# A change to a kernel

A Trainium2 kernel in raw Bass. Each change is traced through the code before it is run; then its result is given, and at the end why.

## The inputs

From the reference program:

~~~python
D_MODEL = 1024
BATCH = 1
SEQ = 512
DEPTH = 2
CHUNK = 64
N_EVEN = (DEPTH + 1) // 2
N_ODD = DEPTH // 2
EPS = 1e-6
POOL_WIDTH = D_MODEL // 2
POOL_WINDOWS = (2, 4, 8, 16)
POOL_N_GROUPS = len(POOL_WINDOWS)
POOL_GROUP = POOL_WIDTH // POOL_N_GROUPS
ATT_HEAD_DIM = 64
ATT_HEADS = (D_MODEL // 2) // ATT_HEAD_DIM
ATT_WIDTH = ATT_HEADS * ATT_HEAD_DIM
ATT_PREV_CHUNKS = 8
REL_CLIP = 256
MIX_IN = POOL_WIDTH + 3 * ATT_WIDTH
MIX_OUT = POOL_WIDTH + ATT_WIDTH
SSM_EXPAND = 2
SSM_D_INNER = SSM_EXPAND * D_MODEL
SSM_HEAD_DIM = 64
SSM_HEADS = SSM_D_INNER // SSM_HEAD_DIM
SSM_GROUPS = 8
SSM_HEADS_PER_GROUP = SSM_HEADS // SSM_GROUPS
SSM_D_STATE = 128
SSM_D_CONV = 4
SSM_CONV_DIM = SSM_D_INNER + 2 * SSM_GROUPS * SSM_D_STATE
SSM_IN = SSM_D_INNER + SSM_CONV_DIM + SSM_HEADS
DT_MIN = 0.001
DT_MAX = 0.1
MOE_GROUPS = 4
MOE_EXPERTS_PER_GROUP = 8
MOE_EXPERTS = MOE_GROUPS * MOE_EXPERTS_PER_GROUP
MOE_TOP_K = 2
MOE_D_FF = D_MODEL // 8
N_EVEN_2 = (DEPTH + 1) // 2
def setup_inputs(seed=0):
    out = dict(first_inputs(seed))
    for name, value in second_inputs(seed + 1).items():
        if name != "x":
            out[name + "_2"] = value
    return out
def setup_inputs(seed=0):
    import zlib
    import numpy as np
    out = dict(_drawn_inputs(seed))
    spreads = {}
    factors = {'pool_scale': 3.438,
     'rel_bias': 4.537,
     'ssm_conv_b': 5.634,
     'ssm_norm_w': 2.728,
     'moe_b_group': 6.864,
     'moe_b_expert': 6.677,
     'ev_q_norm_2': 8.0,
     'ev_k_norm_2': 8.0,
     'ev_v_norm_2': 3.865,
     'od_a_re_2': 64.0,
     'od_log_dt_2': 18.171,
     'od_b_re_2': 29.136,
     'od_b_im_2': 28.168,
     'od_c_re_2': 29.672,
     'od_c_im_2': 29.168,
     'ffn_conv_b_2': 3.437,
     'od_a_im_2': 6.325}
    for name, (base, spread) in spreads.items():
        noise = np.random.default_rng([zlib.crc32(name.encode()), seed]).standard_normal(out[name].shape)
        drawn = base * np.exp(spread * noise) if base else spread * noise
        out[name] = __import__('jax').numpy.asarray(drawn.astype(out[name].dtype))
    for name, factor in factors.items():
        out[name] = (out[name] * factor).astype(out[name].dtype)
    return out
~~~

## The kernel

This version passes the check below. Parts that the changes do not touch are left out, as marked.

~~~python
from contextlib import ExitStack
import concourse.bass as bass
from concourse import mybir
F32 = mybir.dt.float32
F32R = mybir.dt.float32r
I32 = mybir.dt.int32
ACT = mybir.ActivationFunctionType
ALU = mybir.AluOpType
AX = mybir.AxisListType
P = 128
SEQ = 512
D = 1024
KD = D // P
NT = SEQ // P
EPS = 1e-6
# ... lines 16 to 18 left out
HEADS = 8
HD = 64
REL_CLIP = 256
SSM_G = 8
SSM_H = 32
SSM_INNER = 2048
EXPERTS = 32
GROUPS = 4
EPG = 8
NO_ROW = 8192.0
SLOTS = -(-(EXPERTS + (2 * SEQ - EXPERTS) // P) // 4) * 4
FF = 2816
FB = FF // P
# ... lines 32 to 44 left out
class Plan:
    def __init__(self):
        self.unit, self.pair, self.bank = 0, 0, 0
        self.u, self.p, self.b = {}, {}, {}
    def step(self, name, units=0, pairs=0, banks=0):
        self.u[name], self.p[name], self.b[name] = self.unit, self.pair, self.bank
        self.unit += units
        self.pair += pairs
        self.bank += banks
def make_plan():
    plan = Plan()
# ... lines 56 to 64 stand in the diff
        plan.step(f"ple{layer}", units=6, pairs=8)
    norm(0)
    plan.step("ada", banks=2)
    plan.step("columns_rest", banks=5)
# ... lines 69 to 79 stand in the diff
    plan.step("ssmout", units=8, pairs=8)
    norm(3)
    moe(1)
    norm(4)
# ... lines 84 to 107 left out
class Engine:
# ... lines 109 to 113 left out
    def wait(self, sem, events=1):
        entry = self._entry(sem)
        entry[0] += events
        self.e.wait_ge(sem, entry[1] + entry[0])
# ... lines 118 to 120 left out
    def passed(self, sem, events):
        self._entry(sem)[0] += events
    def link(self, ins):
        ins.then_inc(self.chain, 1)
        self.wait(self.chain)
# ... lines 126 to 134 left out
        for sem, n in self.per.items():
# ... lines 136 to 148 left out
def column_vectors(t):
    rows = [
# ... lines 151 to 165 left out
    at, n = {}, 0
    for name, ap in rows:
        at[name] = n
        n += ap.shape[0]
    return rows, at, n
def bcast(ap, dim, n):
    shape = list(ap.shape)
    return ap.unsqueeze(dim).broadcast_to(shape[:dim] + [n] + shape[dim:])
def build(nc, t, out):
    plan = make_plan()
    ctx = ExitStack()
    def sem(name):
        return ctx.enter_context(nc.semaphore(name))
    def sb(name, shape, dt=F32, where=None):
        return (where or ctx).enter_context(nc.sbuf_tensor(name, shape, dt))
    X = sb("X", [P, KD, SEQ])
    HH = sb("HH", [P, KD, SEQ], F32R)
    r = ExitStack()
    HL = sb("HL", [P, KD, SEQ], F32R, r)
# ... lines 185 to 189 left out
    rows, col_at, n_cols = column_vectors(t)
    n_row_tiles = -(-n_cols // P)
    COLS = sb("COLS", [P, n_row_tiles * P])
    IDENT = sb("IDENT", [P, P])
    ONES = sb("ONES", [P, P])
# ... lines 195 to 200 left out
    MOD = sb("MOD", [P, 2 * 6 * KD])
    GAIN = sb("GAIN", [P, 4, KD])
    BOTH_GAIN = sb("BOTH_GAIN", [P, KD])
    SQ = sb("SQ", [P, 2, SEQ])
    RSTD = sb("RSTD", [P, SEQ])
    TMP = sb("TMP", [P, 2, SEQ])
    r = ExitStack()
    ROUTER_W = sb("ROUTER_W", [P, 2, KD, GROUPS + EXPERTS], F32, r)
    ROUTER_B = sb("ROUTER_B", [P, 2, GROUPS + EXPERTS], F32, r)
# ... lines 210 to 224 left out
    MX = sb("MX", [P, 2, 2, NT])
    TURN = sb("TURN", [P, 2])
    SUMS = sb("SUMS", [P, 2, NT])
# ... lines 228 to 234 left out
    GAP0 = sb("GAP0", [P, 40 * 256 - HEADS * SEQ - NT * D - n_row_tiles * P - 640], F32, r)
    ADA_A = sb("ADA_A", [P, 2, 2, D], F32, r)
# ... lines 237 to 243 stand in the diff
    STRIP_ = sb("STRIP_", [P, HEADS, SEQ], F32, r)
# ... lines 245 to 256 left out
    HTOK = sb("HTOK", [P, NT, D], F32, r2)
# ... lines 258 to 260 left out
    XG = sb("XG", [P, 2, D], F32, r)
    OG = sb("OG", [P, 2, D], F32, r)
    GH = sb("GH", [P, 2, KD, P], F32R, r)
    GL = sb("GL", [P, 2, KD, P], F32R, r)
# ... lines 265 to 269 left out
    ROUTER_WH = sb("ROUTER_WH", [P, KD, GROUPS + EXPERTS], F32R, r)
    ROUTER_WL = sb("ROUTER_WL", [P, KD, GROUPS + EXPERTS], F32R, r)
    LOGIT = sb("LOGIT", [P, NT, GROUPS + EXPERTS], F32, r)
# ... lines 273 to 361 left out
    S5_AT = sb("S5_AT", [P, S5_IDX], F32, r)
# ... lines 363 to 373 stand in the diff
    split_hi = sem("split_hi")
    split_ready = sem("split_ready")
    unit_done = sem("unit_done")
    evac = [sem("pair_evacuated0"), sem("pair_evacuated1")]
    bank_ready = sem("bank_ready")
# ... lines 379 to 384 stand in the diff
    ada_used, ada_added = sem("ada_used"), sem("ada_added")
    c_ready = sem("c_ready")
    sq_ready, sq_used, var_ready, root_ready = sem("sq_ready"), sem("sq_used"), sem("var_ready"), sem("root_ready")
    pre_ready, hi_ready, h_ready = sem("pre_ready"), sem("hi_ready"), sem("h_ready")
    norm_pre, norm_hi = sem("norm_pre"), sem("norm_hi")
    part_ready, part_used, total_ready = sem("part_ready"), sem("part_used"), sem("total_ready")
    h_released, cut_hi = sem("h_released"), sem("cut_hi")
    def take_bank(pe, b, turns=0):
        if b // 4 + (0 if isinstance(turns, int) else 1) > 0:
            pe.e.wait_ge(bank_free[b % 4], turns + b // 4)
        return BANK[b % 4]
    def full_bank(eng, b, turns=0):
        eng.e.wait_ge(bank_ready, turns * 4 + (b + 1))
        return BANK[b % 4]
    def take_pair(pe, p, turns=0):
        if p // 2 + (0 if isinstance(turns, int) else 1) > 0:
            pe.e.wait_ge(evac[p % 2], turns + p // 2)
        return PAIR[p % 2]
    def mm3(o, wh, wl, xh, xl, start, stop):
        nc.tensor.matmul(o, wh, xh, start=start, stop=False)
        nc.tensor.matmul(o, wh, xl, start=False, stop=False)
        return nc.tensor.matmul(o, wl, xh, start=False, stop=stop)
# ... lines 407 to 424 left out
    def last_unit(pe, u, pair):
        s = u % 2
        pe.e.wait_ge(split_ready, u + 1)
        for k in range(KD):
            for m in range(2):
                c = (k * 2 + m) * P
                ins = mm3(pair[:, m, :], WH[:, s, c:c + P], WL[:, s, c:c + P], HH[:, k, :], HL[:, k, :], k == 0, k == KD - 1)
            if k < KD - 1:
                ins.then_inc(h_released, 1)
        ins.then_inc(unit_done, 1)
# ... lines 435 to 437 left out
        for tt in range(NT):
# ... lines 439 to 449 left out
        at = (layer * 6 + c) * KD + k
        return MOD[:, at:at + 1]
    def col(name, i):
        at = col_at[name] + i
# ... lines 454 to 459 left out
        return ada_slot(n), len(others), others[-1] if others else None
# ... lines 461 to 467 stand in the diff
                return plan.b[name] + q - first
    def dve_ada(dve, first, last):
# ... lines 470 to 483 left out
    def pe_ada(pe, q, o=None):
        pe.e.wait_ge(ada_used, 4 * (q + 1))
        own = o is None
        if own:
            o = take_bank(pe, ada_bank(q))
        for m in range(KD):
            ins = nc.tensor.matmul(o[:, m:m + 1], ada_sum(q)[:, m * P:m * P + P], ONES[:, 0:1], start=True, stop=True)
        if own:
            ins.then_inc(bank_ready, 1)
        return ins
    def dve_ada_end(dve, q, o=None):
        done, value = ada_added, q - 5
        if o is None:
            b = ada_bank(q)
            o, done, value = full_bank(dve, b), bank_free[b % 4], b // 4 + 1
        at = col_at["ada_b"] + q * KD
        dve.e.tensor_tensor(MOD[:, q * KD:q * KD + KD], o[:, 0:KD], COLS[:, at:at + KD], ALU.add).then_inc(done, 1)
        dve.e.wait_ge(done, value)
        if q % 3 == 1:
            n = q // 3
            w = col_at[("norm1", "norm2")[n % 2]] + n // 2 * KD
            dve.link(dve.e.scalar_tensor_tensor(GAIN[:, n, :], MOD[:, q * KD:q * KD + KD], 1.0, COLS[:, w:w + KD],
                                                ALU.add, ALU.mult))
# ... lines 507 to 516 left out
    def block_unit(w, c0, rows=KD, row0=0):
# ... lines 518 to 529 left out
    def sp_load_all(engine):
# ... lines 531 to 578 left out
        def gate_unit(g):
            half = lambda a: (gates[:, a:a + 4, bass.ds(g, 1), :].rearrange("p k g n -> p k (g n)"),
# ... lines 581 to 590 left out
        for half in range(2):
# ... lines 592 to 605 left out
        pool, link = engine.e, engine.link
# ... lines 607 to 633 left out
        last = min(last, plan.unit)
# ... lines 635 to 666 left out
        for layer in range(2):
# ... lines 668 to 696 left out
    row_dmas, n_small = [0, 0], [0]
# ... lines 698 to 739 left out
    FINAL, PLAIN = 4, 8
    def pe_norm(pe, n):
        bank = take_bank(pe, plan.b[f"norm{n}"])
        for k in range(KD):
            pe.wait(sq_ready)
            ins = nc.tensor.matmul(bank[:], ONES[:], SQ[:, k % 2, :], start=k == 0, stop=k == KD - 1)
            if k < KD - 1:
                ins.then_inc(sq_used, 1)
        ins.then_inc(bank_ready, 1)
# ... lines 749 to 751 left out
    def act_norm_final(act):
        pairs = residual_pairs(FINAL)
# ... lines 754 to 771 left out
    def act_square(act, k):
        if k >= 2:
            act.wait(part_used)
        act.e.activation(SQ[:, k % 2, :], X[:, k, :], ACT.Square).then_inc(part_ready, 1)
        if k == KD - 1:
            act.passed(part_used, 1)
    def dve_sum(dve, k, parts):
        dve.wait(part_ready)
        if k == 1:
            dve.e.tensor_tensor(RSTD[:], parts[:, 0, :], parts[:, 1, :], ALU.add).then_inc(part_used, 2)
        elif k > 1:
            dve.wait(part_used, 2 if k == 2 else 1)
            dve.e.tensor_tensor(RSTD[:], RSTD[:], parts[:, k % 2, :], ALU.add).then_inc(part_used if k < KD - 1 else total_ready, 1)
    def pe_total(pe, n):
        bank = take_bank(pe, plan.b[f"norm{n}"])
        pe.wait(total_ready)
        nc.tensor.matmul(bank[:], ONES[:], RSTD[:], start=True, stop=True).then_inc(bank_ready, 1)
    def act_total_root(act):
# ... lines 790 to 796 stand in the diff
        ins.then_inc(cut_hi, 1)
# ... lines 798 to 804 stand in the diff
        ins.then_inc(h_ready, 1)
        dve.passed(h_ready, 1)
    def read_pair(eng, p):
        eng.e.wait_ge(evac[p % 2], p // 2 + 1)
    def dve_norm_final(dve):
        at = col_at["final"], col_at["norm_mix"]
        dve.link(dve.e.tensor_tensor(BOTH_GAIN[:], COLS[:, at[0]:at[0] + KD], COLS[:, at[1]:at[1] + KD], ALU.mult))
        b = plan.b[f"norm{FINAL}"]
        dve.e.tensor_scalar(FINAL_VAR, full_bank(dve, b)[:], 1.0 / D, EPS, ALU.mult, ALU.add).then_inc(bank_free[b % 4], 1)
# ... lines 814 to 816 left out
        dve.e.scalar_tensor_tensor(RSTD[:], FINAL_VAR, EPS, RSTD[:], ALU.mult, ALU.add).then_inc(var_ready, 1)
        dve.wait(root_ready)
        dve.e.reciprocal(RSTD[:], RSTD[:]).then_inc(bank_free[b % 4], 1)
# ... lines 820 to 830 left out
    def act_root(act, tile, ready):
        act.wait(ready)
        act.e.activation(tile, tile, ACT.Sqrt).then_inc(root_ready, 1)
    def residual_pairs(n):
        last = plan.p[f"norm{n}"]
# ... lines 836 to 840 left out
    def act_norm(act, n):
        pairs = residual_pairs(n)
        if n == 0:
            b = plan.b["load"] + KD - 1
            act.e.wait_ge(bank_free[b % 4], b // 4 + 1)
        for k in range(KD):
# ... lines 847 to 857 stand in the diff
            act.e.activation(HH[:, k, :], norm_buffer(k), ACT.Copy).then_inc(norm_hi, 1)
    def pool_norm(pool):
        for k in range(KD):
            pool.wait(norm_hi)
            pool.e.tensor_tensor(HL[:, k, :], norm_buffer(k), HH[:, k, :].bitcast(F32), ALU.subtract).then_inc(h_ready, 1)
    def dve_rstd(dve, total, tile, count):
        ins = dve.e.tensor_scalar(tile, total, 1.0 / count, EPS, ALU.mult, ALU.add)
        ins.then_inc(var_ready, 1)
        dve.wait(root_ready)
        dve.link(dve.e.reciprocal(tile, tile))
    def dve_root(dve, n):
        b = plan.b[f"norm{n}"]
        bank = full_bank(dve, b)
        dve.e.tensor_scalar(RSTD[:], bank[:], 1.0 / D, EPS, ALU.mult, ALU.add).then_inc(var_ready, 1)
        dve.wait(root_ready)
        dve.e.reciprocal(RSTD[:], RSTD[:]).then_inc(bank_free[b % 4], 1)
        dve.e.wait_ge(bank_free[b % 4], b // 4 + 1)
    def dve_norm(dve, n):
# ... lines 876 to 900 left out
    def dve_residual(dve, name, n, units_per_pair, gate, first=0):
        for i in range(first, n):
            p = plan.p[name] + i
            pair = full_pair(dve, plan.u[name] + (i + 1) * units_per_pair - 1, p)
            c = 2 * (i % 4)
            if gate is None:
                dve.e.tensor_tensor(X[:, c:c + 2, :], pair[:], X[:, c:c + 2, :], ALU.add).then_inc(evac[p % 2], 1)
            else:
                for m in range(2):
                    ins = dve.e.scalar_tensor_tensor(X[:, c + m, :], pair[:, m, :], mod(*gate, c + m), X[:, c + m, :],
                                                     ALU.mult, ALU.add)
                ins.then_inc(evac[p % 2], 1)
    def pe_matrix(pe, name, n, first=0):
        for i in range(first, n):
            unit_channels(pe, plan.u[name] + i, take_pair(pe, plan.p[name] + i), hh, hl, KD)
# ... lines 916 to 924 left out
    def act_copy_pairs(act, name, first, n, to, tokens, func=ACT.Copy):
# ... lines 926 to 963 left out
    def dve_ada_mixin(dve):
        dve_ada(dve, 8, 16)
        for q in range(4, 6):
            full_bank(dve, ada_bank(q - 2))
            dve_ada(dve, 4 * q, 4 * q + 4)
        for q in range(2, 6):
# ... lines 970 to 978 stand in the diff
        dve.e.wait_ge(unit_done, plan.u["mixin"] + 8)
# ... lines 980 to 989 left out
    def act_pool(act):
        for g in range(4):
            act.wait(pre_ready)
            act.e.activation(HH[:, g, :], TMP[:, g % 2, :], ACT.Copy).then_inc(hi_ready, 1)
# ... lines 994 to 1008 left out
    def pe_attention(pe, n, q, k, v, s, pt, fox):
        w = att_sems[n]
        p0 = plan.p[f"att{n}"]
# ... lines 1012 to 1024 left out
        def turned(h):
# ... lines 1026 to 1134 left out
        high(HEADS // 2 - 1)
    def pe_after_h(pe, pairs):
# ... lines 1137 to 1143 stand in the diff
    y_landed = [sem("y_landed0"), sem("y_landed1")]
    w2_landed = [sem("w2_landed0"), sem("w2_landed1")]
    narrow_ready = sem("narrow_ready")
    IN_PLACE = OG[:, 0, :].rearrange("p (r n) -> p r n", n=P)
    IN_SLOT = OG[:, 1, 0:2 * NT * SLOTS].rearrange("p (r n) -> p r n", n=SLOTS)
    def dve_cut_narrow(dve, wh, wl, w):
        dve.link(dve.e.tensor_copy(wh, w))
        dve.e.tensor_tensor(wl, w, wh.bitcast(F32), ALU.subtract).then_inc(narrow_ready, 1)
    def pe_logits(pe, b, wh, wl, n, fresh):
        pe.wait(narrow_ready)
        bank = take_bank(pe, b)
        for k in range(KD):
            if fresh:
                pe.wait(h_ready)
            ins = mm3(bank[0:n, :], wh[:, k, :], wl[:, k, :], HH[:, k, :], HL[:, k, :], k == 0, k == KD - 1)
        ins.then_inc(bank_ready, 1)
        pe.e.wait_ge(bank_free[b % 4], b // 4 + 1)
        bank = take_bank(pe, b + 1)
        for tt in range(NT):
            ins = nc.tensor.transpose(bank[:, tt * n:tt * n + n], RSTD[0:n, tt * P:tt * P + P], IDENT[0:n, 0:n])
        ins.then_inc(bank_ready, 1)
    def dve_logits(dve, b, n):
        bank = full_bank(dve, b)
        dve.e.tensor_copy(RSTD[0:n, :], bank[0:n, :]).then_inc(bank_free[b % 4], 1)
        return full_bank(dve, b + 1)[:, 0:NT * n].rearrange("p (t n) -> p t n", n=n)
    def dve_first_max(dve, values, best, mark, scratch, n):
        dve.link(dve.e.tensor_reduce(best, values, AX.X, ALU.max))
        dve.link(dve.e.tensor_tensor(scratch, values, bcast(best, 2, n), ALU.is_equal))
        dve.link(dve.e.tensor_tensor(scratch, scratch, bcast(FALLING[:, EPG - n:EPG], 1, NT), ALU.mult))
        first = GATE[:, 11, :, 0]
        dve.link(dve.e.tensor_reduce(first, scratch, AX.X, ALU.max))
# ... lines 1175 to 1185 stand in the diff
        gprob = GATE[:, 4, :, 3]
        es, es2 = GATE[:, 5], GATE[:, 6]
# ... lines 1188 to 1196 left out
        dve.e.tensor_tensor(expo[:, :, GROUPS], top2, top1, ALU.subtract).then_inc(w["exp_in"], 1)
        for r, e in enumerate((e1, e2)):
            ins = dve.e.tensor_tensor(MASK[:, r].rearrange("p t (g e) -> p t g e", e=EPG), bcast(e, 2, GROUPS),
# ... lines 1200 to 1205 stand in the diff
        dve.link(dve.e.tensor_tensor(SHARE[:, 0, :], SHARE[:, 0, :], gprob, ALU.mult))
        dve.link(dve.e.reciprocal(SHARE[:, 0, :], SHARE[:, 0, :]))
        dve.link(dve.e.tensor_tensor(SHARE[:, 1, :], SHARE[:, 0, :], expo[:, :, GROUPS], ALU.mult))
        b += 1
        bank = full_bank(dve, b)
        place, rows = (bank[:, i * NT * EXPERTS:(i + 1) * NT * EXPERTS].rearrange("p (t e) -> p t e", e=EXPERTS) for i in range(2))
# ... lines 1212 to 1220 left out
        for tt in range(1, NT):
# ... lines 1222 to 1231 left out
        dve.link(dve.e.scalar_tensor_tensor(ROW_PLACE[:], ROW_SLOT[:], -float(P), pos, ALU.mult, ALU.add))
        dve.e.tensor_tensor(IN_PLACE, bcast(PLACE_AT[:], 1, 2 * NT), bcast(ROW_PLACE[:], 2, P), ALU.is_equal)
# ... lines 1234 to 1239 stand in the diff
        b += 1
        v = SLOT_ROW[:]
        dve.wait(w["experts"])
        dve.e.tensor_scalar(v, full_bank(dve, b)[:, 0:SLOTS], NO_ROW, None, ALU.add).then_inc(bank_free[b % 4], 1)
        dve.e.wait_ge(bank_free[b % 4], b // 4 + 1)
# ... lines 1245 to 1253 stand in the diff
                o = pair[:, k // 4, (k % 4) * P:(k % 4) * P + P]
                nc.tensor.matmul(o, HH[:, k, tt * P:tt * P + P], IDENT_R[:], start=True, stop=False)
                ins = nc.tensor.matmul(o, HL[:, k, tt * P:tt * P + P], IDENT_R[:], start=False, stop=True)
            ins.then_inc(w["summed"], 1)
# ... lines 1258 to 1260 left out
        bank = take_bank(pe, b + 2)
        both = BOTH[:].rearrange("p t e -> p (t e)")
        nc.tensor.matmul(bank[:, 0:NT * EXPERTS], STRICT[:], both, start=True, stop=True)
        nc.tensor.matmul(bank[:, NT * EXPERTS:2 * NT * EXPERTS], ONES[:], both, start=True, stop=True).then_inc(bank_ready, 1)
# ... lines 1265 to 1267 left out
        bank = take_bank(pe, b + 3)
# ... lines 1269 to 1271 left out
    def dve_router_weights(dve, layer):
        if layer == 0:
            dve.e.wait_ge(small_landed, 16 * n_small[0])
        dve.e.tensor_copy(IDENT_R[:], IDENT[:])
        dve.e.tensor_tensor(STRICT[:], LATER[:, 0:P], IDENT[:], ALU.subtract)
# ... lines 1277 to 1295 stand in the diff
        with eng.loop(SLOTS // 2 - 1, per) as e:
# ... lines 1297 to 1302 left out
    def pe_moe(pe, layer):
        w, u0 = moe_sems, plan.u[f"moe{layer}"]
        rows_of = lambda s: XG[:, s % 2, :].rearrange("p (c k) -> p c k", k=KD)
        def rows(e, s):
# ... lines 1307 to 1310 left out
            ins.then_inc(w["rows"], 1)
# ... lines 1312 to 1325 left out
        def down(e, s):
# ... lines 1327 to 1333 left out
            ins.then_inc(w["down"], 1)
        def step(e, s):
            if stage(e, s, -1):
                rows(e, s + 1)
            if stage(e, s, 1):
                turn(e, s - 1)
            if stage(e, s):
                up(e, s)
# ... lines 1342 to 1347 stand in the diff
            pair = take_pair(pe, rows_pair(layer, SLOTS) + i)
# ... lines 1349 to 1353 left out
    def act_moe(act, layer):
        w, u0 = moe_sems, plan.u[f"moe{layer}"]
        def rows(e, s):
            act.wait(w["rows"])
            act.e.activation(GH[:, s % 2].rearrange("p (b k) n -> p b (k n)", b=2), PAIR[rows_pair(layer, s) % 2][:], ACT.Copy)\
                 .then_inc(w["rows_hi"], 1)
        def turned(e, s):
            b = slot_bank(layer, s, 1)
            bank = full_bank(act, b, turns(e, 1))
            act.e.activation(HT[:, s % 2, :], bank[:, 0:P], ACT.Copy).then_inc(bank_free[b % 4], 1)
# ... lines 1364 to 1381 left out
        def step(e, s):
            if stage(e, s, -1):
                rows(e, s + 1)
            if stage(e, s, 1):
                turned(e, s - 1)
            if stage(e, s, -1):
                weights(e, s + 1)
            if stage(e, s):
                hidden(e, s)
            if stage(e, s, 1):
                output(e, s - 1)
        slot_loop(act, first, step, {w["rows"]: 2, w["down"]: 2})
        for c in range(2):
            act.e.wait_ge(scattered[c], 16 * (SLOTS // 2) * (layer + 1))
        for tt in range(NT):
            to = (XG, OG)[tt % 2]
            if tt >= 2:
                act.e.wait_ge(w["combined"], 4 * layer + tt - 1)
# ... lines 1400 to 1405 stand in the diff
            p = rows_pair(layer, s)
            dve.wait(w["rows_hi"])
            dve.e.tensor_tensor(GL[:, s % 2].rearrange("p (b k) n -> p b (k n)", b=2), PAIR[p % 2][:],
                                GH[:, s % 2].rearrange("p (b k) n -> p b (k n)", b=2).bitcast(F32), ALU.subtract).then_inc(evac[p % 2], 1)
# ... lines 1410 to 1420 left out
        def step(e, s):
            if stage(e, s, -1):
                rows(e, s + 1)
                weights(e, s + 1)
# ... lines 1425 to 1430 stand in the diff
            dve.link(dve.e.tensor_scalar(HTOK[:, tt, :], src[:, 0, :], SHARE[:, 0, tt:tt + 1], None, ALU.mult))
            dve.e.scalar_tensor_tensor(HTOK[:, tt, :], src[:, 1, :], SHARE[:, 1, tt:tt + 1], HTOK[:, tt, :], ALU.mult, ALU.add)\
                 .then_inc(w["combined"], 1)
        for i in range(4):
            p = rows_pair(layer, SLOTS) + i
            dve.wait(w["y_turned"])
            for m in range(2):
# ... lines 1438 to 1451 stand in the diff
        pool.e.iota(PLACE_AT[:], [[1, P]], base=0, channel_multiplier=0, allow_small_or_imprecise_dtypes=True)
        pool.e.iota(SLOT_ROW[:], [[P, SLOTS]], base=0, channel_multiplier=0, allow_small_or_imprecise_dtypes=True)\
# ... lines 1454 to 1457 left out
        def gather(s):
            if s >= 2:
                p = rows_pair(layer, s - 2)
                pool.e.wait_ge(evac[p % 2], p // 2 + 1)
            pool.e.indirect_dma_start(XG[:, s % 2, :], None, htok_dram, bass.IndirectOffsetOnAxis(ap=GATHER_I[:, s:s + 1], axis=0),
                                      bounds_check=SEQ - 1, oob_is_err=False).then_inc(gathered[s % 2], 16)
        def scatter(s):
            p = rows_pair(layer, s) + 1
            pool.e.wait_ge(evac[p % 2], p // 2 + 1)
# ... lines 1467 to 1477 left out
    def sp_moe(engine, layer):
# ... lines 1479 to 1487 left out
        def down(i, s):
# ... lines 1489 to 1511 left out
    def at(expr, n, size=1):
# ... lines 1513 to 1537 left out
        bank = take_bank(pe, b + 1)
        for tt in range(NT):
# ... lines 1540 to 1542 left out
        bank = take_bank(pe, b + 2)
        for tt in range(NT):
# ... lines 1545 to 1560 left out
    def dve_dt(dve):
# ... lines 1562 to 1564 left out
        logits = dve_logits(dve, b, SSM_H)
# ... lines 1566 to 1589 left out
        first, tiles, step = conv_tiles(c, j)
# ... lines 1591 to 1606 left out
        first, tiles, step = conv_tiles(c, j)
# ... lines 1608 to 1642 left out
        bank = take_bank(pe, ssm_heads_bank(c, m), turns(e, 4))
# ... lines 1644 to 1655 left out
        bank = take_bank(pe, ssm_norm_bank(c), turns(e, 4))
# ... lines 1657 to 1714 left out
        bank = full_bank(dve, ssm_norm_bank(c), turns(e, 4))
# ... lines 1716 to 1807 left out
    def act_ssm_out(act, half):
        if half == 0:
            act.e.wait_ge(unit_done, plan.u["ssmout"])
        for k in range(KD):
            if half:
                if k < KD - 1:
                    act.wait(h_released)
# ... lines 1815 to 1818 left out
            act.e.activation(HH[:, k, :], G[:, half * KD + k, :], ACT.Copy).then_inc(hi_ready, 1)
    g_ready = sem("g_ready")
    def dve_ssm_out(dve):
# ... lines 1822 to 1829 stand in the diff
            dve.e.tensor_tensor(HL[:, k, :], G[:, half * KD + k, :], HH[:, k, :].bitcast(F32), ALU.subtract)\
                 .then_inc(h_ready, 1)
        dve.passed(h_ready, KD)
    def dve_ssm_out_pair(dve, half, i):
        p = plan.p["ssmout"] + 4 * half + i
        pair = full_pair(dve, plan.u["ssmout"] + 4 * half + i, p)
        for m in range(2):
            c = 2 * i + m
            ins = dve.e.scalar_tensor_tensor(X[:, c, :], pair[:, m, :], mod(1, 2, c), X[:, c, :], ALU.mult, ALU.add)
        ins.then_inc(evac[p % 2], 1)
    def pe_ssm_out_unit(pe, half, i):
        u, pair = plan.u["ssmout"] + 4 * half + i, take_pair(pe, plan.p["ssmout"] + 4 * half + i)
# ... lines 1842 to 1848 stand in the diff
    def pe_ssm_out(pe):
# ... lines 1850 to 1853 left out
    def evin_copied(eng, first):
        for p in (plan.p["evin"] + first, plan.p["evin"] + first + 1):
            eng.e.wait_ge(evac[p % 2], p // 2 + 1)
# ... lines 1857 to 1907 left out
    def dve_evin(dve):
# ... lines 1909 to 1911 left out
        logits = dve_logits(dve, b, HEADS)
# ... lines 1913 to 1972 left out
        last = plan.b["qknorm"] + 4 * i + 3
# ... lines 1974 to 1991 left out
    def pe_ffn(pe, layer):
        w, u0, p0 = ffn_sems, plan.u[f"ffn{layer}"], plan.p[f"ffn{layer}"]
# ... lines 1994 to 2008 left out
    def act_ffn(act, layer):
        w, p0 = ffn_sems, plan.p[f"ffn{layer}"]
# ... lines 2011 to 2032 left out
    def act_down(act, layer):
        p0 = plan.p[f"ffn{layer}"] + FB
# ... lines 2035 to 2040 left out
    def dve_ffn(dve, layer):
        w, u0, p0 = ffn_sems, plan.u[f"ffn{layer}"], plan.p[f"ffn{layer}"]
# ... lines 2043 to 2095 left out
        b, u0, p0 = plan.b[f"ple_rows{layer}"], plan.u[f"ple{layer}"], plan.p[f"ple{layer}"]
# ... lines 2097 to 2104 left out
        for half in range(2):
# ... lines 2106 to 2118 left out
        p0 = plan.p[f"ple{layer}"]
# ... lines 2120 to 2125 left out
        p0 = plan.p["ple0"] + 4
# ... lines 2127 to 2136 left out
        u0, p0 = plan.u[f"ple{layer}"], plan.p[f"ple{layer}"]
# ... lines 2138 to 2167 left out
        u0, p0 = plan.u["glu"], plan.p["glu"]
# ... lines 2169 to 2216 left out
        bank = take_bank(pe, b)
# ... lines 2218 to 2243 left out
        bank = full_bank(dve, b)
# ... lines 2245 to 2428 left out
        bank = take_bank(pe, s5_a(k, 2), t2(e, 3))
# ... lines 2430 to 2434 left out
        bank = take_bank(pe, s5_a(k, 3), t2(e, 3))
# ... lines 2436 to 2450 left out
        bank = take_bank(pe, s5_y(k), t2(e, 3))
# ... lines 2452 to 2457 left out
        bank = take_bank(pe, s5_out(k), t2(e, 3))
# ... lines 2459 to 2476 left out
        def step(e, k):
            if e is not None or k < KD - 1:
                pe_s5_prepare(pe, e, k + 1)
            pe_s5_output(pe, e, k)
# ... lines 2481 to 2510 left out
    def act_s5(act):
        w, b = s5_sems, plan.b["s5c"]
        for m in range(4):
            bank = full_bank(act, b + m)[:].rearrange("p (t h c) -> p t h c", h=2, c=S5_C)
            for h in range(2):
                rows = slice(h * HD, h * HD + HD)
# ... lines 2517 to 2521 left out
        def step(e, k):
            if e is not None or k < KD - 1:
                act_s5_prepare(act, e, k + 1)
            if e is not None or k:
                act_s5_gelu(act, e, k - 1)
            act_s5_output(act, e, k)
# ... lines 2528 to 2554 left out
    def dve_s5_prepare(dve, e, k):
# ... lines 2556 to 2565 left out
        for h in range(2):
            rows = slice(h * HD, h * HD + HD)
# ... lines 2568 to 2601 left out
        bank = full_bank(dve, b, t2(e, 3))
# ... lines 2603 to 2613 left out
        def step(e, k):
            if e is not None or k < KD - 1:
                dve_s5_prepare(dve, e, k + 1)
            if e is not None or k:
                dve_s5_skip(dve, e, k - 1)
            dve_s5_states(dve, e, k)
            if e is not None or k:
                dve_s5_rest(dve, e, k - 1)
# ... lines 2622 to 2628 left out
        for half in range(2):
# ... lines 2630 to 2648 left out
    def act_program(act):
        act_loads(act.e)
        act_x(act)
        act_norm(act, 0)
# ... lines 2653 to 2667 stand in the diff
        act_s5_rows(act)
        act_evin(act)
# ... lines 2670 to 2688 left out
    def pe_program(pe):
        pe_start(pe)
        pe_norm(pe, 0)
        pe_ada(pe, 0)
        pe_ada(pe, 1)
# ... lines 2694 to 2713 stand in the diff
        pe_evin(pe)
        pe_gmlp(pe)
# ... lines 2716 to 2727 left out
    def dve_program(dve):
        dve_start(dve)
# ... lines 2730 to 2744 stand in the diff
        dve_norm(dve, 2)
# ... lines 2746 to 2753 stand in the diff
        dve_evin(dve)
        dve_gmlp(dve)
# ... lines 2756 to 2771 left out
    def pool_program(pool):
# ... lines 2773 to 2776 left out
        pool_norm(pool)
        split_units(pool.e, 2, 4)
# ... lines 2779 to 2790 stand in the diff
        split_units(pool.e, plan.u["norm5"] + 2, plan.u["glu"] + 2)
# ... lines 2792 to 2831 left out
~~~

## The check

Each version is built for the chip and then run in the instruction-level simulator with its race detector on. The run must end, and the outputs must be finite and agree with the reference within bounds. A version can fail by a data race, a semaphore race, a deadlock, NaN or inf, wrong values, a read of memory that it has not written, or a refusal by the build. The simulator fills memory that was never written with NaN and refuses most reads of bytes that still belong to an earlier tile.

## Change 1, to the kernel above

~~~diff
--- before.py
+++ after.py
@@ -56,9 +56,10 @@
     plan.step("columns", banks=1)
     plan.step("load", banks=8)
     def norm(n):
-        plan.step(f"norm{n}", banks=1)
+        plan.step(f"norm{n}", banks=0 if n in (1, 3) else 1)
     def moe(layer):
-        plan.step(f"moe{layer}", units=SLOTS, pairs=NT + 2 * SLOTS + 4, banks=4 + 2 * SLOTS)
+        plan.step(f"moe{layer}", units=SLOTS, pairs=NT + 2 * SLOTS + 4, banks=5)
+        plan.step(f"slots{layer}", banks=2 * SLOTS)
     def ffn(layer):
         plan.step(f"ffn{layer}", units=34, pairs=26)
     def ple(layer):
@@ -69,11 +70,13 @@
     plan.step("mixin", units=8, pairs=8)
     plan.step("ada_mixin", banks=4)
     plan.step("pool", banks=4)
+    plan.step("shift0", banks=1)
     plan.step("att0", pairs=2 * HEADS, banks=4 * HEADS)
     plan.step("mixout", units=4, pairs=4)
     norm(1)
+    moe(0)
     plan.step("ada_norm1", banks=3)
-    moe(0)
+    plan.step("shift1", banks=1)
     norm(2)
     plan.step("dt", banks=4)
     plan.step("ssm", units=24, pairs=24, banks=8 * SSM_G)
@@ -237,7 +240,7 @@
     ADA_SUM0 = sb("ADA_SUM0", [P, D], F32, r)
     ADA_B = sb("ADA_B", [P, 2, 2, D], F32, r)
     ADA_SUM2 = sb("ADA_SUM2", [P, D], F32, r)
-    GAP1 = sb("GAP1", [P, 4 * P], F32, r)
+    ADA_SUM3 = sb("ADA_SUM3", [P, D], F32, r)
     ADA_SUM1 = sb("ADA_SUM1", [P, D], F32, r)
     r.close()
     r = region()
@@ -363,11 +366,17 @@
     FIRST = sb("FIRST", [P, S5_N], F32, r)
     Y4 = sb("Y4", [P, 4, S5_N], F32, r)
     r.close()
+    SHIFT_ROW = GL[:, 0].rearrange("p k n -> p (k n)").bitcast(F32)
+    LOGIT_ROW = TMP[:, 0, :]
+    SHIFT_W = RSTD[:, 0:KD * (GROUPS + EXPERTS)].rearrange("p (k n) -> p k n", k=KD)
+    SHIFT_B = RSTD[:, KD * (GROUPS + EXPERTS):(KD + 1) * (GROUPS + EXPERTS)]
+    TOKEN_RSTD = SUMS[:, 0, :]
     PAIR = [ctx.enter_context(nc.psum_tensor(f"PAIR{i}", [P, 2, SEQ], F32)) for i in range(2)]
     BANK = [ctx.enter_context(nc.psum_tensor(f"BANK{i}", [P, SEQ], F32)) for i in range(4)]
     strip_dram = nc.dram_tensor("strip_scratch", (P, HEADS, 640), F32, kind="Internal").ap()
     rel_dram = nc.dram_tensor("rel_scratch", (HEADS, 640), F32, kind="Internal").ap()
     htok_dram = nc.dram_tensor("htok_scratch", (SEQ, D), F32, kind="Internal").ap()
+    shift_dram = nc.dram_tensor("shift_scratch", (2, D), F32, kind="Internal").ap()
     y_dram = nc.dram_tensor("y_scratch", (2 * SEQ, D), F32, kind="Internal").ap()
     acs_dram = nc.dram_tensor("acs_scratch", (SSM_H, SEQ), F32, kind="Internal").ap()
     landed = [sem("unit_landed0"), sem("unit_landed1")]
@@ -379,6 +388,7 @@
     bank_free = [sem(f"bank_free{i}") for i in range(4)]
     consts_ready = sem("consts_ready")
     dve_chain, act_chain, pool_chain = sem("dve_chain"), sem("act_chain"), sem("pool_chain")
+    shift_saved, shift_landed = sem("shift_saved"), sem("shift_landed")
     x_landed, small_landed = sem("x_landed"), sem("small_landed")
     rows_landed = [sem("rows_landed"), sem("more_rows_landed")]
     ada_landed = [sem(f"ada_landed{i}") for i in range(4)]
@@ -461,7 +471,7 @@
     def ada_piece(slot):
         return (ADA_A, ADA_B)[slot // 2][:, slot % 2]
     def ada_sum(q):
-        return ADA_SUM0 if q == 11 else ADA_SUM1 if q % 2 else ADA_SUM0 if q < 6 else ADA_SUM2
+        return ADA_SUM3 if q == 11 else ADA_SUM1 if q % 2 else ADA_SUM0 if q < 6 else ADA_SUM2
     def ada_bank(q):
         for name, first, n in (("ada", 0, 2), ("ada_mixin", 2, 4), ("ada_norm1", 9, 3)):
             if first <= q < first + n:
@@ -790,7 +800,7 @@
         act.e.activation(MX[:, 0, 0, 0:1], ONES[:, 0:1], ACT.Sqrt)
         act_root(act, RSTD[:], var_ready)
     def act_cut(act, n, k):
-        if n in (6, 9):
+        if n in (1, 3, 6, 9):
             ins = act.e.activation(HH[:, k, :], X[:, k, :], ACT.Identity, scale=norm_gain[n](k))
         else:
             ins = act.e.activation(HH[:, k, :], X[:, k, :], ACT.Copy)
@@ -798,7 +808,7 @@
     def dve_cut(dve, n, k):
         dve.wait(cut_hi)
         high = HH[:, k, :].bitcast(F32)
-        if n in (6, 9):
+        if n in (1, 3, 6, 9):
             ins = dve.e.scalar_tensor_tensor(HL[:, k, :], X[:, k, :], norm_gain[n](k), high, ALU.mult, ALU.subtract)
         else:
             ins = dve.e.tensor_tensor(HL[:, k, :], X[:, k, :], high, ALU.subtract)
@@ -847,11 +857,15 @@
             if k == 0 or pairs[k] != pairs[k - 1]:
                 for p in (pairs[k] - 1, pairs[k]):
                     act.e.wait_ge(evac[p % 2], p // 2 + 1)
+            if n:
+                act_square(act, k)
+                continue
             if k >= 2:
                 act.wait(sq_used)
             act.e.activation(SQ[:, k % 2, :], X[:, k, :], ACT.Square).then_inc(sq_ready, 1)
         act.e.activation(MX[:, 0, 0, 0:1], ONES[:, 0:1], ACT.Sqrt)
-        act.wait(sq_used)
+        if n == 0:
+            act.wait(sq_used)
         act_root(act, RSTD[:], var_ready)
         for k in range(KD):
             act.wait(norm_pre)
@@ -970,9 +984,16 @@
             dve_ada_end(dve, q)
     def dve_mixout(dve):
         att_full(dve, 0, HEADS - 2, 3)
-        for i in range(4):
-            dve_ada(dve, 40 + 2 * i, 42 + 2 * i)
+        for i in range(3):
+            dve_ada(dve, 40 + 3 * i, min(43 + 3 * i, 48))
+            if i == 2:
+                dve_router_weights(dve, 0)
             dve_residual(dve, "mixout", i + 1, 1, (0, 2), i)
+        for k in range(KD):
+            if k == KD - 2:
+                dve_residual(dve, "mixout", 4, 1, (0, 2), 3)
+            dve_cut(dve, 1, k)
+            dve_sum(dve, k, SQ)
     def dve_pool(dve):
         for g in range(4):
             dve_pool_window(dve, g)
@@ -1137,7 +1158,7 @@
         for s in range(2):
             pe.e.wait_ge(evac[s], pairs // 2)
     moe_sems = {s: sem(f"moe_{s}") for s in ("exp_in", "exp_out", "consts", "mask", "experts", "mapped", "index", "saved", "rows_hi", "silu",
-                                             "summed", "rows", "down", "combined",
+                                             "summed", "rows", "down", "combined", "shift",
                                              "y_turned")}
     gathered = [sem("gathered0"), sem("gathered1")]
     scattered = [sem("scattered0"), sem("scattered1")]
@@ -1175,11 +1196,24 @@
         dve.link(dve.e.tensor_tensor(mark, scratch, bcast(first, 2, n), ALU.is_equal))
     def dve_router(dve, layer):
         w = moe_sems
-        b = plan.b[f"moe{layer}"]
-        logits = dve_logits(dve, b, GROUPS + EXPERTS)
+        b, n = plan.b[f"moe{layer}"], GROUPS + EXPERTS
+        dve.e.tensor_copy(LOGIT_ROW[0:n, :], full_bank(dve, b)[0:n, :]).then_inc(bank_free[b % 4], 1)
         b += 1
-        dve.e.tensor_tensor(LOGIT[:], logits, bcast(ROUTER_B[:, layer, :], 1, NT), ALU.add).then_inc(bank_free[b % 4], 1)
+        dve.e.tensor_scalar(TOKEN_RSTD, full_bank(dve, b)[:, 0:NT], 1.0 / D, EPS, ALU.mult, ALU.add).then_inc(bank_free[b % 4], 1)
+        dve.wait(root_ready)
+        dve.link(dve.e.reciprocal(TOKEN_RSTD, TOKEN_RSTD))
+        b += 1
+        logits = full_bank(dve, b)[:, 0:NT * n].rearrange("p (t n) -> p t n", n=n)
+        dve.e.tensor_tensor(LOGIT[:], logits, bcast(TOKEN_RSTD, 2, n), ALU.mult).then_inc(bank_free[b % 4], 1)
         dve.e.wait_ge(bank_free[b % 4], b // 4 + 1)
+        dve.link(dve.e.tensor_tensor(LOGIT[:], LOGIT[:], bcast(ROUTER_B[:, layer, :], 1, NT), ALU.add))
+        def by_token(tt):
+            p = plan.p[f"moe{layer}"] + tt
+            if tt == 0:
+                dve.wait(shift_landed, 16)
+            dve.wait(w["summed"])
+            dve.e.scalar_tensor_tensor(HTOK[:, tt, :].rearrange("p (b n) -> p b n", b=2), PAIR[p % 2][:], TOKEN_RSTD[:, tt:tt + 1],
+                                       SHIFT_ROW.rearrange("p (b n) -> p b n", b=2), ALU.mult, ALU.add).then_inc(evac[p % 2], 1)
         gl = LOGIT[:, :, 0:GROUPS]
         group, e1, e2, scratch = GATE[:, 0, :, 0:GROUPS], GATE[:, 1], GATE[:, 2], GATE[:, 3]
         gmax, top1, top2 = GATE[:, 4, :, 0], GATE[:, 4, :, 1], GATE[:, 4, :, 2]
@@ -1200,6 +1234,8 @@
                                       bcast(group, 3, EPG), ALU.mult)
         dve.link(ins)
         dve.e.tensor_tensor(BOTH[:], MASK[:, 0], MASK[:, 1], ALU.add).then_inc(w["mask"], 1)
+        by_token(0)
+        by_token(1)
         dve.wait(w["exp_out"])
         dve.e.tensor_reduce(gprob, expo[:, :, 0:GROUPS], AX.X, ALU.add)
         dve.link(dve.e.tensor_scalar(SHARE[:, 0, :], expo[:, :, GROUPS], 1.0, None, ALU.add))
@@ -1234,6 +1270,8 @@
         dve.link(dve.e.tensor_tensor(IN_SLOT, bcast(SLOT_AT[:], 1, 2 * NT), bcast(ROW_SLOT[:], 2, SLOTS), ALU.is_equal))
         dve.e.tensor_tensor(IN_SLOT, IN_SLOT, bcast(ROW_AT[:].rearrange("p r t -> p (r t)"), 2, SLOTS), ALU.mult)\
              .then_inc(w["mapped"], 1)
+        by_token(2)
+        by_token(3)
         dve.link(dve.e.tensor_tensor(OWNER[:], bcast(end, 1, SLOTS), bcast(SLOT_AT[:], 2, EXPERTS), ALU.is_le))
         dve.link(dve.e.tensor_reduce(SLOT_E[:], OWNER[:], AX.X, ALU.add))
         dve.e.tensor_scalar(SLOT_I[:], SLOT_E[:], float(EXPERTS - 1), None, ALU.min).then_inc(w["experts"], 1)
@@ -1245,9 +1283,62 @@
         dve.link(dve.e.tensor_scalar(SLOT_E[:], v, SEQ - 0.5, float(SEQ), ALU.is_gt, ALU.mult))
         dve.link(dve.e.tensor_tensor(GATHER_I[:], v, SLOT_E[:], ALU.subtract))
         dve.e.tensor_copy(SCATTER_I[:], v).then_inc(w["index"], 1)
+    def pe_shift(pe, layer):
+        b = plan.b[f"shift{layer}"]
+        pe.wait(moe_sems["shift"])
+        nc.tensor.matmul(take_bank(pe, b)[:, 0:GROUPS + EXPERTS], ONES[:], SHIFT_B, start=True, stop=True).then_inc(bank_ready, 1)
+    def act_shift_save(act, layer):
+        b = ada_bank(6 * layer + 3)
+        act.e.wait_ge(bank_free[b % 4], b // 4 + 1)
+        at = (6 * layer + 3) * KD
+        act.e.dma_start(shift_dram[layer].rearrange("(k p) -> p k", p=P), MOD[:, at:at + KD]).then_inc(shift_saved, 16)
+    def act_shift_load(act, layer):
+        act.wait(shift_saved, 16)
+        act.e.dma_start(SHIFT_ROW, shift_dram[layer].partition_broadcast(P)).then_inc(shift_landed, 16)
+    def dve_shift(dve, layer):
+        if layer == 0:
+            dve.e.wait_ge(small_landed, 16 * n_small[0])
+        q = 6 * layer + 3
+        shift = MOD[:, q * KD:q * KD + KD]
+        dve.link(dve.e.tensor_tensor(SHIFT_W, ROUTER_W[:, layer], bcast(shift, 2, GROUPS + EXPERTS), ALU.mult))
+        dve.e.tensor_reduce(SHIFT_B, SHIFT_W.rearrange("p k n -> p n k"), AX.X, ALU.add).then_inc(moe_sems["shift"], 1)
+    def dve_shift_end(dve, layer):
+        b = plan.b[f"shift{layer}"]
+        bias = ROUTER_B[:, layer, :]
+        dve.e.tensor_tensor(bias, full_bank(dve, b)[:, 0:GROUPS + EXPERTS], bias, ALU.add).then_inc(bank_free[b % 4], 1)
+    def pe_router_logits(pe, layer):
+        b, n = plan.b[f"moe{layer}"], GROUPS + EXPERTS
+        pe.wait(narrow_ready)
+        bank = take_bank(pe, b)
+        for k in range(KD):
+            pe.wait(h_ready)
+            ins = mm3(bank[0:n, :], ROUTER_WH[:, k, :], ROUTER_WL[:, k, :], HH[:, k, :], HL[:, k, :], k == 0, k == KD - 1)
+        ins.then_inc(bank_ready, 1)
+        pe.wait(total_ready)
+        bank = take_bank(pe, b + 1)
+        for tt in range(NT):
+            ins = nc.tensor.matmul(bank[:, tt:tt + 1], RSTD[:, tt * P:tt * P + P], ONES[:, 0:1], start=True, stop=True)
+        ins.then_inc(bank_ready, 1)
+        pe.e.wait_ge(bank_free[b % 4], b // 4 + 1)
+        bank = take_bank(pe, b + 2)
+        for tt in range(NT):
+            ins = nc.tensor.transpose(bank[:, tt * n:tt * n + n], LOGIT_ROW[0:n, tt * P:tt * P + P], IDENT[0:n, 0:n])
+        ins.then_inc(bank_ready, 1)
+    def act_router_cut(act, n):
+        p0 = plan.p[f"norm{n}"] - 4
+        for k in range(KD):
+            read_pair(act, p0 + k // 2)
+            if k == 0:
+                act_shift_load(act, n // 2)
+            if k < KD - 2:
+                act.wait(h_released)
+            act_cut(act, n, k)
+            act_square(act, k)
+        act.passed(h_released, 1)
+        act.e.activation(MX[:, 0, 0, 0:1], ONES[:, 0:1], ACT.Sqrt)
     def pe_router(pe, layer):
-        w, b, p0 = moe_sems, plan.b[f"moe{layer}"], plan.p[f"moe{layer}"]
-        pe_logits(pe, b, ROUTER_WH, ROUTER_WL, GROUPS + EXPERTS, True)
+        w, b, p0 = moe_sems, plan.b[f"moe{layer}"] + 1, plan.p[f"moe{layer}"]
+        pe_router_logits(pe, layer)
         def by_token(tt):
             pair = take_pair(pe, p0 + tt)
             for k in range(KD):
@@ -1277,19 +1368,20 @@
         dve_cut_narrow(dve, ROUTER_WH[:], ROUTER_WL[:], ROUTER_W[:, layer])
     def act_router(act, layer):
         w, p0 = moe_sems, plan.p[f"moe{layer}"]
+        b = plan.b[f"moe{layer}"] + 1
+        act.e.wait_ge(bank_free[b % 4], b // 4 + 1)
+        act.e.activation(TOKEN_RSTD, TOKEN_RSTD, ACT.Sqrt).then_inc(root_ready, 1)
         act.wait(w["exp_in"])
         expo = GATE[:, 7, :, 0:GROUPS + 1]
         act.e.activation(expo, expo, ACT.Exp).then_inc(w["exp_out"], 1)
         for tt in range(NT):
-            act.wait(w["summed"])
             p = p0 + tt
-            act.e.activation(HTOK[:, tt, :].rearrange("p (b n) -> p b n", b=2), PAIR[p % 2][:], ACT.Copy).then_inc(evac[p % 2], 1)
             act.e.wait_ge(evac[p % 2], p // 2 + 1)
             act.e.dma_start(htok_dram[tt * P:tt * P + P, :], HTOK[:, tt, :]).then_inc(w["saved"], 16)
     def rows_pair(layer, s):
         return plan.p[f"moe{layer}"] + NT + 2 * s
     def slot_bank(layer, s, turned):
-        return plan.b[f"moe{layer}"] + 4 + 2 * s + turned
+        return plan.b[f"slots{layer}"] + 2 * s + turned
     def slot_loop(eng, first, step, per):
         first()
         step(None, 0)
@@ -1342,6 +1434,10 @@
             if stage(e, s, 1):
                 down(e, s - 1)
         slot_loop(pe, lambda: rows(None, 0), step, {gathered[0]: 16, gathered[1]: 16, w2_landed[0]: 16, w2_landed[1]: 16})
+        if layer == 0:
+            for q in range(9, 12):
+                pe_ada(pe, q)
+            pe_shift(pe, 1)
         for tt in range(NT):
             pe.wait(w["combined"])
         for i in range(4):
@@ -1400,6 +1496,8 @@
             for r in range(2):
                 row = r * SEQ + tt * P
                 act.e.dma_start(to[:, r, :], y_dram[row:row + P, :]).then_inc(y_landed[tt % 2], 16)
+        if layer == 0:
+            act_shift_save(act, 1)
     def dve_moe(dve, layer):
         w, u0 = moe_sems, plan.u[f"moe{layer}"]
         def rows(e, s):
@@ -1425,6 +1523,10 @@
             if stage(e, s):
                 hidden(e, s)
         slot_loop(dve, first, step, {w["rows_hi"]: 2, w["silu"]: 2})
+        if layer == 0:
+            for q in range(9, 12):
+                dve_ada_end(dve, q)
+            dve_shift(dve, 1)
         for tt in range(NT):
             src = (XG, OG)[tt % 2]
             dve.wait(y_landed[tt % 2], 32)
@@ -1438,14 +1540,16 @@
                 c = 2 * i + m
                 ins = dve.e.scalar_tensor_tensor(X[:, c, :], PAIR[p % 2][:, m, :], mod(layer, 5, c), X[:, c, :], ALU.mult, ALU.add)
             ins.then_inc(evac[p % 2], 1)
-            if layer and i:
+            if i:
                 for k in (2 * i - 2, 2 * i - 1):
-                    dve_sum(dve, k, TMP)
-        if layer:
-            for k in (KD - 2, KD - 1):
-                dve_sum(dve, k, TMP)
+                    dve_sum(dve, k, TMP if layer else SQ)
+        for k in (KD - 2, KD - 1):
+            dve_sum(dve, k, TMP if layer else SQ)
+        if layer == 0:
+            dve_shift_end(dve, 1)
     def pool_moe(pool, layer):
         w = moe_sems
+        pool.wait(total_ready, 2 if layer else 1)
         pool.e.memset(XG[:], 0.0)
         pool.e.iota(SLOT_AT[:], [[1, SLOTS]], base=0, channel_multiplier=0, allow_small_or_imprecise_dtypes=True)
         pool.e.iota(ROW_AT[:], [[SEQ, 2], [P, NT]], base=-int(NO_ROW), channel_multiplier=1, allow_small_or_imprecise_dtypes=True)
@@ -1822,8 +1926,14 @@
         dve.e.tensor_copy(RSTD[:, 0:1], ONES[:, 0:1]).then_inc(g_ready, 1)
         dve_ssm_out_low(dve, 1)
         dve_ssm_out_pair(dve, 0, 3)
-        for i in range(4):
+        dve_router_weights(dve, 1)
+        for i in range(3):
             dve_ssm_out_pair(dve, 1, i)
+        for k in range(KD):
+            if k == KD - 2:
+                dve_ssm_out_pair(dve, 1, 3)
+            dve_cut(dve, 3, k)
+            dve_sum(dve, k, SQ)
     def dve_ssm_out_low(dve, half):
         for k in range(KD):
             dve.wait(hi_ready)
@@ -1842,7 +1952,7 @@
         if i == 0:
             first_unit(pe, u, pair, pe.seen(h_ready))
             pe.passed(h_ready, KD)
-        elif half == 0 and i == 3:
+        elif i == 3:
             last_unit(pe, u, pair)
         else:
             unit_channels(pe, u, pair, hh, hl, KD)
@@ -2653,15 +2763,16 @@
         act_small_loads(act)
         act_mixin(act)
         act_pool(act)
+        act_shift_save(act, 0)
         act_attention(act, 0, S0, PT0)
-        act_norm(act, 1)
+        act_router_cut(act, 1)
         act_router(act, 0)
         act_moe(act, 0)
         act_norm(act, 2)
         act_dt(act)
         act_ssm(act)
         act_ssm_out(act, 1)
-        act_norm(act, 3)
+        act_router_cut(act, 3)
         act_router(act, 1)
         act_moe(act, 1)
         act_norm_final(act)
@@ -2694,20 +2805,18 @@
         pe_columns_rest(pe)
         pe_mixin(pe)
         pe_pool(pe)
+        pe_shift(pe, 0)
         pe_attention(pe, 0, Q0, K0, V0, S0, PT0, False)
         pe_banks_read(pe, plan.b["att0"])
         pe_after_h(pe, plan.p["mixout"])
-        pe_matrix(pe, "mixout", 4)
-        pe_norm(pe, 1)
-        for q in range(9, 12):
-            pe_ada(pe, q)
+        pe_matrix(pe, "mixout", 3)
+        last_unit(pe, plan.u["mixout"] + 3, take_pair(pe, plan.p["mixout"] + 3))
         pe_router(pe, 0)
         pe_moe(pe, 0)
-        pe_norm(pe, 2)
+        pe_total(pe, 2)
         pe_dt(pe)
         pe_ssm(pe)
         pe_ssm_out(pe)
-        pe_norm(pe, 3)
         pe_router(pe, 1)
         pe_moe(pe, 1)
         pe_norm_final(pe)
@@ -2730,15 +2839,13 @@
         dve_columns_rest(dve)
         dve_norm(dve, 0)
         dve_ada_mixin(dve)
+        dve_shift(dve, 0)
         dve_pool(dve)
+        dve_shift_end(dve, 0)
         dve_strip(dve)
         dve.wait(strip_ready)
         dve_attention(dve, 0, S0, lambda h: STRIP[:, h, :])
         dve_mixout(dve)
-        dve_router_weights(dve, 0)
-        dve_norm(dve, 1)
-        for q in range(9, 12):
-            dve_ada_end(dve, q)
         dve_router(dve, 0)
         dve_moe(dve, 0)
         dve_cut_narrow(dve, DT_WH[:], DT_WL[:], DT_W[:])
@@ -2746,8 +2853,6 @@
         dve_dt(dve)
         dve_ssm(dve)
         dve_ssm_out(dve)
-        dve_router_weights(dve, 1)
-        dve_norm(dve, 3)
         dve_router(dve, 1)
         dve_moe(dve, 1)
         dve_norm_final(dve)
@@ -2779,12 +2884,10 @@
         split_units(pool.e, 4, 6)
         pool_strip(pool.e)
         split_units(pool.e, 6, plan.u["moe0"])
-        pool_norm(pool)
         pool_moe(pool, 0)
         split_units(pool.e, plan.u["norm2"], plan.u["norm2"] + 2)
         pool_norm(pool)
         split_units(pool.e, plan.u["norm2"] + 2, plan.u["moe1"])
-        pool_norm(pool)
         pool_moe(pool, 1)
         split_units(pool.e, plan.u["norm5"], plan.u["norm5"] + 2)
         pool_norm(pool)
~~~

### Trace

1. Hunks, in order.
   - Plan: norm1 and norm3 take 0 banks; moe takes 5 and `slots` 80; `shift0` and `shift1` take 1 each; `ada_norm1` moves behind moe0.
   - GAP1 becomes ADA_SUM3 (512 → 1024 words); `ada_sum(11)` uses it.
   - New views: SHIFT_ROW (GL), LOGIT_ROW (TMP), SHIFT_W and SHIFT_B (RSTD), TOKEN_RSTD (SUMS). New `shift_dram`, `shift_saved`, `shift_landed`, "shift".
   - `act_cut` and `dve_cut` apply gain for n = 1, 3. `act_norm` with n > 0 squares through `act_square`.
   - `dve_mixout` and `dve_ssm_out` interleave cuts and sums. The router scales after the matmul; HTOK is written by DVE.
   - moe0's tail holds ada 9..11 and shift 1. `pool_moe` waits for `total_ready`. Programs follow.

2. Bank numbers. Columns 0, load 1..8, norm0 9, ada 10..11, columns_rest 12..16, ada_mixin 17..20, pool 21..24, shift0 25, att0 26..57, moe0 58..62, slots0 63..142, ada_norm1 143..145, shift1 146, norm2 147. Do PE increments match? The moe increments are logits, token sums, transposes, place and slots: five. `pe_router` starts at base+1, so `b + 2` and `b + 3` are base+3 and base+4. DVE adds 1 four times and arrives at the same numbers. PE issues 9..11, then shift, then `pe_total(pe, 2)`, which is plan order.

3. Does the slot loop depend on the base modulo 4? `take_bank` uses `turns + b // 4`, and two slots advance four banks, so any base works. Code in attention or ssm that assumes a residue is left out.

4. Shift path, layer 0. `dve_shift` follows `dve_ada_end` for q = 3, which waits on its own increment, so MOD is complete. SHIFT_W takes RSTD 0..287 and SHIFT_B 288..323, within 512. ONES times SHIFT_B sums partitions, giving the same value on all 128, as ROUTER_B needs. PE waits for "shift", then for `bank_free[1] >= 6` from bank 21, which DVE's pool work gives. DVE reads the bank only after `dve_pool`. No cycle. Whether `dve_pool` writes RSTD in between is not printed.

5. Mixout, first trips. DVE runs ada 40..42, 43..45 and 46..47, so all eight pieces are covered. `ada_used` reaches 48 for q = 11. Residuals 0..2 follow. PE's last unit needs pair p0+1 evacuated, which residual 1 does. ACT k=0 waits for the evacuation of pair p0 and for the first `h_released`, which PE gives after its k=0 matmuls. ACT then writes HH[:,0] and DVE writes HL[:,0] after `cut_hi`. TensorE matmuls complete in program order, so both m reads are over.

6. Middle and last trips. k=5 takes the sixth `h_released`. k=6 and 7 do not wait for it, but `read_pair` of p0+3 requires residual 3, which waits for the last unit's `unit_done`. `act.passed(h_released, 1)` makes 7, the number `last_unit` gives. DVE issues residual 3 before cut 6, and ACT's cut 6 waits on it, so there is no deadlock. X read in `dve_cut` is ordered through evac and `cut_hi`, which covers DVE's unsafe same-engine read after write.

7. `part_used`: k=1 adds 2, k=2..6 add 5, total 7. ACT waits at k=2..7 (6) and passes 1; DVE waits 2+1·5 = 7. At k=4 ACT waits for 3, which is k=2's read of SQ slot 0. Each reuse is covered. The last sum gives `total_ready`.

8. Could the next squaring overwrite SQ slot 1 before k=7's sum has read it? ACT has not waited on `total_ready`, but PE has, its token matmul feeds DVE, and ACT waits for `bank_free` of base+1. That chain orders it.

9. Router. PE waits for `narrow_ready`, eight `h_ready`, then `total_ready`. Column tt of base+1 is RSTD-slice transposed times ones, the token's sum of squares; four `start=True` matmuls on disjoint columns do not accumulate. ACT waits for `bank_free` of base+1, takes Sqrt, increments `root_ready`; DVE inverts with a link. LOGIT is multiplied, waited for, then biased. Algebra: (x·gain·W)·rstd + shift·W + b equals the old logits. HTOK gets gain·x·rstd + shift, also the old value.

10. Pair order. DVE takes tokens 0 and 1 after "mask" and before `exp_out`, and 2 and 3 after "mapped". PE's third token needs evac of the first, which precedes DVE's wait for the place bank. ACT gives `exp_out` before waiting on any evac. Either possible PE placement closes. One PSUM operand per DVE instruction is legal.

11. SHIFT_ROW. The save waits for q=3 or q=9 through `bank_free`; the load waits 16 more each time; DVE waits 16 more each time. DVE reads GL[:,0] before its own slot-loop writes. GL's overlay against ADA pieces still read by DVE after pair 0 is not visible.

12. moe0 tail. PE's bank 143 needs `bank_free[3] >= 35`, from bank 139. ACT has issued four y loads, then needs `combined`, which DVE gives after `dve_shift(1)`; nothing there needs ACT. `dve_sum` k=1 overwrites SHIFT_B: is the shift matmul done? DVE has waited for `y_turned`, a later PE increment, so it is. `dve_shift_end` reads bank 146 before norm2's bank 147.

13. ADA sums for q=9, 10 and 11 now live through the whole slot loop in SUM1, SUM2 and SUM3. SUM0 was swapped for SUM3, which suggests a considered overlay, but region offsets are left out and SUM1 moves 512 words. Neither overlap nor space can be formed from the print.

14. Removed waits. `sq_used` for n=0 still balances: 6 waits plus 1 against 7. `pool_norm` leaves with its ACT and DVE partners; `h_ready` still rises 8 each. Pool's `total_ready` targets are 1 and 3, matching norm1 and norm1..3. `norm_gain[1]` and `[3]` entries are not printed; GAIN for q=4 and q=10 is written before use.

15. Weighing. Every printed count, bank order and dependency closes. The riskiest access is RSTD's reuse for SHIFT_B against the norm2 sums, closed by `dve.wait(w["y_turned"])`. What is left is the unseen overlay of ADA_SUM1..3 and GL, where a data race would be the first form of failure. The forecast is a pass.

Verdict before the run: it passes the check (chance of passing: 73 in 100).

### Result

The version was refused by the build.

~~~text
ValueError: Your last dimension for shift_scratch ap.ap=[[1, 128], [128, 8]] isn't contiguous! This results in O(n) DMAs for 1 element each. Fix or silence with `dma_start(..., allow_slow_non_contiguous=True)` or `with nc.allow_non_contiguous_dma(reason=...)`, which add [1, 1] padding
  line 2903, in build: @block.scalar
  line 2906, in _: act_program(act)
  line 2766, in act_program: act_shift_save(act, 0)
  line 1294, in act_shift_save: act.e.dma_start(shift_dram[layer].rearrange("(k p) -> p k", p=P), MOD[:, at:at + KD]).then_inc(shift_saved, 16)
~~~

## Trying a fix

The build refuses the save in `act_shift_save`. The pattern `[[1, 128], [128, 8]]` belongs to the DRAM side: under "(k p) -> p k" partition p starts at word p, and its eight values k lie 128 words apart. The last dimension therefore steps 128 and would move one element per descriptor. The added line that writes `shift_dram` this way set it off; the trace checked its ordering, not its layout. One repair is to make each partition's eight words adjacent in DRAM and still give `HTOK` feature k·128+p. Storing the vector as "(p k)" does the first. The broadcast load stays contiguous and fills `SHIFT_ROW` at 8p+k, so its only printed reader, `by_token`, has to permute. A compute operand may step by 8 in its free dimension, whereas permuting in the load would repeat the slip. Both layers use this one save; no other printed new DMA has it.

~~~diff
--- before.py
+++ after.py
@@ -1213,6 +1213,7 @@
                 dve.wait(shift_landed, 16)
             dve.wait(w["summed"])
-            dve.e.scalar_tensor_tensor(HTOK[:, tt, :].rearrange("p (b n) -> p b n", b=2), PAIR[p % 2][:], TOKEN_RSTD[:, tt:tt + 1],
-                                       SHIFT_ROW.rearrange("p (b n) -> p b n", b=2), ALU.mult, ALU.add).then_inc(evac[p % 2], 1)
+            dve.e.scalar_tensor_tensor(HTOK[:, tt, :].rearrange("p (k n) -> p k n", k=KD),
+                                       PAIR[p % 2][:].rearrange("p b (k n) -> p (b k) n", n=P), TOKEN_RSTD[:, tt:tt + 1],
+                                       SHIFT_ROW.rearrange("p (n k) -> p k n", k=KD), ALU.mult, ALU.add).then_inc(evac[p % 2], 1)
         gl = LOGIT[:, :, 0:GROUPS]
         group, e1, e2, scratch = GATE[:, 0, :, 0:GROUPS], GATE[:, 1], GATE[:, 2], GATE[:, 3]
@@ -1292,5 +1293,5 @@
         act.e.wait_ge(bank_free[b % 4], b // 4 + 1)
         at = (6 * layer + 3) * KD
-        act.e.dma_start(shift_dram[layer].rearrange("(k p) -> p k", p=P), MOD[:, at:at + KD]).then_inc(shift_saved, 16)
+        act.e.dma_start(shift_dram[layer].rearrange("(p k) -> p k", p=P), MOD[:, at:at + KD]).then_inc(shift_saved, 16)
     def act_shift_load(act, layer):
         act.wait(shift_saved, 16)
~~~

The DRAM pattern becomes `[[8, 128], [1, 8]]`, whose last dimension is contiguous. In `by_token` all three tensors have shape 128 by 8 by 128, and element (k, n) is feature k·128+n in each, so the values hold. No semaphore count or allocation changes. The added risk is small: the merged view of `PAIR` must be accepted. The larger risk is a fault that the refusal hid, above all the unprinted overlays of GL and the ADA sums. Chance of passing: 74 in 100.

The patched version passed the check.

The run confirms that the contiguous save is accepted and that the permuted read of `SHIFT_ROW` yields the reference values, though the patched version was not run on a chip. The patch cures the fault: the save's layout itself changes, with no added wait. It gives up unit-step reads of `SHIFT_ROW` in `by_token`, which now step 8 words. The two hunks were tested only together.

## Why change 1 failed

The deciding rule is the builder's: in a raw Bass kernel like this one, without explicit permission, a DMA's last dimension may not be strided. It comes from the message; the Trainium skill's page on DMA gives the cost, one descriptor per element when the last dimension is strided. Before the change nothing needed protection here, since `shift_dram` and its save did not exist. The rule guards the number of descriptors, not the values.

On a chip. The build refuses this version, so no program exists and nothing reaches a chip.

The trace in hindsight. Step 11 went wrong. It followed the save only through its semaphores ("The save waits for q=3 or q=9 through `bank_free`; the load waits 16 more each time") and never wrote out the access pattern of the rearranged `shift_dram` view, although P and D are printed. The neighbouring load, `shift_dram[layer].partition_broadcast(P)`, keeps a contiguous last dimension, so the contrast was on the page.

Step 15's "Every printed count, bank order and dependency closes" left the legality of the DMA operands out, and its forecast of a pass, with a data race as the first form of failure, was wrong. Step 14 holds on Pool: `pool.wait(total_ready, 2 if layer else 1)` reaches 1 and 3, the second because norm2's sums now give `total_ready` as well. The overlay doubt in step 13 was not what the run met, and the patched version passed with the overlays unchanged.

To carry over. When a change adds a DMA with a rearranged DRAM view, write out its [step, count] list: if the last dimension is strided, as `[128, 8]` is here, and the call has no explicit permission for a non-contiguous pattern, this builder refuses it in a raw Bass kernel like this one, whatever the semaphores say.
